# A change to a kernel

A Trainium2 kernel in raw Bass. Each change is traced through the code before it is run; then its result is given, and at the end why.

## The inputs

From the reference program:

~~~python
D_MODEL = 1024
BATCH = 1
SEQ = 256
DEPTH = 1
A_HEADS = 8
A_KV_HEADS = 2
A_HEAD_DIM = 64
IDX_HEADS = 8
IDX_DIM = 64
TOPK_MAX = 256
B_HEADS = 8
B_HEAD_DIM = 64
A_WIDTH = A_HEADS * A_HEAD_DIM
B_WIDTH = B_HEADS * B_HEAD_DIM
MIX_WIDTH = A_WIDTH + B_WIDTH
A_KV_WIDTH = A_KV_HEADS * A_HEAD_DIM
IDX_Q_WIDTH = IDX_HEADS * IDX_DIM
IN_SPLITS = (A_WIDTH, A_KV_WIDTH, A_KV_WIDTH, IDX_Q_WIDTH, IDX_DIM, IDX_HEADS,
             B_WIDTH, B_WIDTH, B_WIDTH, B_HEADS)
IN_COLS = sum(IN_SPLITS)
Q_BLOCK = 128
N_GROUPS = 4
EXPERTS_PER_GROUP = 8
N_EXPERTS = N_GROUPS * EXPERTS_PER_GROUP
TOPK_EXPERT = 2
D_FF_EXPERT = D_MODEL // 4
N_MOD = 6
EPS = 1e-6
HG_HEADS = 4
HG_KDIM = 128
HG_VDIM = 128
HG_WIDTH = HG_HEADS * HG_KDIM
CHUNK = 32
LRU_WIDTH = 512
LRU_BLOCKS = 8
LRU_BLOCK_DIM = LRU_WIDTH // LRU_BLOCKS
CONV_WIDTH = 4
LRU_C = 8.0
D_MIX = HG_WIDTH + LRU_WIDTH
D_IN = 4 * HG_WIDTH + 2 * LRU_WIDTH
D_FF = -(-8 * D_MODEL // (3 * 256)) * 256
def setup_inputs(seed=0):
    out = dict(first_inputs(seed))
    for name, value in second_inputs(seed + 1).items():
        if name != "x":
            out[name + "_2"] = value
    return out
def setup_inputs(seed=0):
    import zlib
    import numpy as np
    out = dict(_drawn_inputs(seed))
    spreads = {}
    factors = {'g_mix': 2.753,
     'g_out_a': 8.0,
     'g_out_b': 8.0,
     'g_ffn': 7.174,
     'b_group': 8.0,
     'b_router': 8.0,
     'g_final': 15.637,
     'mix_norm_w_2': 3.579,
     'hg_norm_w_2': 24.143,
     'lru_ba_2': 55.975,
     'lru_bx_2': 40.81,
     'ffn_norm_w_2': 13.013,
     'final_norm_w_2': 7.468,
     'conv_b_2': 5.985}
    for name, (base, spread) in spreads.items():
        noise = np.random.default_rng([zlib.crc32(name.encode()), seed]).standard_normal(out[name].shape)
        drawn = base * np.exp(spread * noise) if base else spread * noise
        out[name] = __import__('jax').numpy.asarray(drawn.astype(out[name].dtype))
    for name, factor in factors.items():
        out[name] = (out[name] * factor).astype(out[name].dtype)
    return out
~~~

## The kernel

This version passes the check below. Parts that the changes do not touch are left out, as marked.

~~~python
from contextlib import ExitStack
import concourse.bass as bass
from concourse import mybir
F32 = mybir.dt.float32
I32 = mybir.dt.int32
U32 = mybir.dt.uint32
ALU = mybir.AluOpType
ACT = mybir.ActivationFunctionType
AX = mybir.AxisListType
ENG = mybir.EngineType
P = 128
L = 256
BLK = L // P
D = 1024
KT = D // P
EPS = 1e-6
HEADS = 8
HD = 64
SCALE = HD ** -0.5
# ... lines 20 to 22 left out
GROUPS, PER_GROUP = 4, 8
EXPERTS = GROUPS * PER_GROUP
FE = 256
PAIRS = 2 * L
WIN = 64
# ... lines 28 to 30 left out
CHUNK = 32
CHUNKS = L // CHUNK
CONV = 4
# ... lines 34 to 40 stand in the diff
SLOTS = 4
SLOT_F = KT * 776
# ... lines 43 to 56 stand in the diff
         + [("down", c, 1) for c in range(DOWN_N)])
NUMBER = {(kind, c): n for n, (kind, c, _) in enumerate(ORDER)}
ARRIVED = []
_counts = [0] * SLOTS
for _n, (_, _, _dmas) in enumerate(ORDER):
# ... lines 62 to 64 left out
PE_USED = [sum(kind != "ada" for kind, _, _ in ORDER[:n + 1]) for n in range(len(ORDER))]
USED0 = PE_USED[EXPERT0] - 1
assert EXPERTS % SLOTS == 0
PA_ROWS = {}
PB_ROWS = {}
for _rows, _list in ((PA_ROWS, [("c", 8), ("b_ada", 48), ("g_mix", 8), ("g_ffn", 8), ("g_final", 8)]),
                     (PB_ROWS, [("g_out_a", 4), ("g_out_b", 4), ("mix2", 8), ("ffn2", 8), ("final2", 8),
                                ("lb0", 4), ("lb1", 4), ("hg_norm", 1), ("conv_w", 16), ("conv_b", 4),
                                ("lru_ba", 4), ("lru_bx", 4), ("lru_a", 4)])):
    _at = 0
    for _name, _k in _list:
# ... lines 76 to 82 stand in the diff
        self.n = 0
    def up(self, k=1):
        self.n += k
        return self.n
def build(nc, x, c, w_ada, b_ada, g_mix, w_in, b_forget, g_out_a, g_out_b, w_out, g_ffn, w_group,
          b_group, w_router, b_router, w_gate, w_up, w_down, g_final, mix_norm_w_2, w_in_2, hg_lb_2,
          hg_norm_w_2, conv_w_2, conv_b_2, lru_wa_2, lru_ba_2, lru_wx_2, lru_bx_2, lru_a_2, w_out_2,
          ffn_norm_w_2, w_gate_up_2, w_down_2, final_norm_w_2, out):
    with ExitStack() as ctx:
        def sb(name, shape, dt=F32):
            return ctx.enter_context(nc.sbuf_tensor(name, shape, dt))
        def sem(name):
            return ctx.enter_context(nc.semaphore(name))
        ring = sb("ring", [P, SLOTS, SLOT_F])
        xT = sb("xT", [P, KT, L])
        hT = sb("hT", [P, KT, L])
        sq = sb("sq", [P, KT, L])
        mixT = sb("mixT", [P, KT, L])
        tok = sb("tok", [P, BLK, D])
        ident = sb("ident", [P, P])
# ... lines 103 to 105 left out
        parB = sb("parB", [P, PB_N])
# ... lines 107 to 115 left out
        def cut(at, *shape):
            n = 1
            for s in shape:
                n *= s
            v = arena[:, at:at + n]
            if len(shape) == 2:
                v = v.rearrange("p (a b) -> p a b", b=shape[1])
            if len(shape) == 3:
                v = v.rearrange("p (a b c) -> p a b c", b=shape[1], c=shape[2])
            return v
        qA = cut(0, 4, L)
        qI = cut(1024, 4, L)
        qB = cut(2048, 4, L)
        kB = cut(3072, 4, L)
        kA = cut(4096, L)
        kI = cut(4352, L)
        kA_swap = cut(14240, L)
        vA = cut(4608, BLK, 128)
        vB = cut(4864, BLK, 512)
        NK = P + L
        score = cut(5888, NK)
        left = cut(6272, NK)
        relu = cut(6656, 2, NK)
        sel_bias = cut(7424, NK)
# ... lines 140 to 144 left out
        causal = cut(11008, L)
# ... lines 146 to 150 left out
        forget = cut(12960, 3, BLK * 8)
# ... lines 152 to 170 left out
        wr = sb("wr", [P, KT, GROUPS + EXPERTS])
# ... lines 172 to 197 left out
        sqf = sq[:].rearrange("p k t -> p (k t)")
        tokf = tok[:].rearrange("p b d -> p (b d)")
# ... lines 200 to 219 left out
        g_pen = piece(472, BLK, GROUPS)
# ... lines 221 to 232 left out
        t4 = small[:, 16:20]
        u4 = small[:, 20:24]
        t8 = small[:, 24:32]
        m4 = small[:, 32:36]
# ... lines 237 to 244 stand in the diff
        xT_tr, xT_ready = sem("xT_tr"), sem("xT_ready")
        silu_c_ready, ada_done, mod_ready = sem("silu_c_ready"), sem("ada_done"), sem("mod_ready")
        sq_ready = [sem(f"sq_ready{i}") for i in range(7)]
        ssq_ready = [sem(f"ssq_ready{i}") for i in range(7)]
        std_ready = [sem(f"std_ready{i}") for i in range(7)]
        scaled = [sem(f"scaled{i}") for i in range(6)]
# ... lines 251 to 258 stand in the diff
        probs_ready, diag_ready = sem("probs_ready"), sem("diag_ready")
        pt_done, pt_taken, pv_done, pv_taken = sem("pt_done"), sem("pt_taken"), sem("pv_done"), sem("pv_taken")
# ... lines 261 to 267 left out
        k_moved = sem("k_moved")
# ... lines 269 to 283 left out
        gelu_in, gelu_sig, lru_par = sem("gelu_in"), sem("gelu_sig"), sem("lru_par")
# ... lines 285 to 289 left out
        otr_done, otr_taken_a, otr_taken_v, stored = sem("otr_done"), sem("otr_taken_a"), sem("otr_taken_v"), sem("stored")
        block = ctx.enter_context(nc.Block())
# ... lines 292 to 298 stand in the diff
            return weights("ada", ch, KT, ADA_W)
        def slot(n):
            return ring[:, n % SLOTS, :]
        def weights(kind, c, k, n):
            return slot(NUMBER[kind, c])[:, 0:k * n].rearrange("p (k n) -> p k n", n=n)
# ... lines 304 to 308 left out
        def _(sp):
            def free(n):
# ... lines 311 to 317 stand in the diff
                n = NUMBER["ada", c]
                free(n)
                sp.dma_start(weights("ada", c, KT, ADA_W),
                             w_ada[0].rearrange("(k p) n -> p k n", p=P)[:, :, c * ADA_W:(c + 1) * ADA_W]
                             ).then_inc(arrived[n % SLOTS], 16)
# ... lines 323 to 336 stand in the diff
                sp.dma_start(weights("out", ch, KT, 512),
                             w_out[0].rearrange("(k p) n -> p k n", p=P)[:, :, ch * 512:ch * 512 + 512]
                             ).then_inc(arrived[n % SLOTS], 16)
# ... lines 340 to 346 stand in the diff
                    gu_w, dn = expert_weights(s)
                    sp.wait_ge(chunk_used, i * SLOTS + (USED0 + u - SLOTS + 1))
                    e = bass.ds(i * SLOTS + u, 1)
                    sp.dma_start(gu_w[:, 0].rearrange("p k n -> p (k n)"), gate_d[:, e, :].rearrange("p e f -> p (e f)")
                                 ).then_inc(arrived[s], 16)
                    sp.dma_start(gu_w[:, 1].rearrange("p k n -> p (k n)"), up_d[:, e, :].rearrange("p e f -> p (e f)")
                                 ).then_inc(arrived[s], 16)
                    sp.dma_start(dn, down_d[:, e, :, :].rearrange("p e k d -> p (e k) d")
                                 ).then_inc(arrived[s], 16)
            in2 = w_in_2[0].rearrange("(k p) n -> p k n", p=P)
            for ch, parts in enumerate([[(256, 1024)], [(0, 256), (1024, 1536)], [(2048, 2816)],
# ... lines 358 to 361 left out
                for lo, hi in parts:
                    sp.dma_start(w[:, :, at:at + hi - lo], in2[:, :, lo:hi]).then_inc(arrived[n % SLOTS], 16)
# ... lines 364 to 387 left out
            for b in range(BLK):
                sp.wait_ge(otr_taken_a, b + 1)
                sp.wait_ge(otr_taken_v, b + 1)
                sp.dma_start(out[0, b * P:(b + 1) * P, :], tok[:, b, :]).then_inc(stored, 16)
            sp.wait_ge(stored, 16 * BLK)
        @block.gpsimd
        def _(pool):
            step = Count()
            pool.memset(ident[:], 0.0).then_inc(pool_step, 1)
            pool.memset(ones[:], 1.0).then_inc(consts_ready, 1)
            pool.memset(tri[:], 1.0).then_inc(pool_step, 1)
            pool.memset(causal[:], 0.0).then_inc(pool_step, 1)
# ... lines 400 to 405 left out
            pool.affine_select(out=ident[:], in_=ident[:], compare_op=ALU.not_equal, fill=1.0, base=0,
                               pattern=[[-1, P]], channel_multiplier=1).then_inc(consts_ready, 1)
            pool.affine_select(out=tri[:], in_=tri[:], compare_op=ALU.is_ge, fill=0.0, base=0,
                               pattern=[[1, L]], channel_multiplier=-1).then_inc(consts_ready, 1)
            pool.affine_select(out=causal[:, P:L], in_=causal[:, P:L], compare_op=ALU.is_ge, fill=NEG, base=0,
                               pattern=[[-1, P]], channel_multiplier=1).then_inc(consts_ready, 1)
            pool.affine_select(out=head_row[:], in_=head_row[:], compare_op=ALU.is_equal, fill=0.0,
                               base=0, pattern=[[1, HEADS], [0, P]], channel_multiplier=-1
                               ).then_inc(consts_ready, 1)
            pool.affine_select(out=strict[:], in_=strict[:], compare_op=ALU.is_gt, fill=0.0, base=0,
                               pattern=[[1, P]], channel_multiplier=-1).then_inc(consts_ready, 1)
            pool.affine_select(out=in_chunk[:], in_=in_chunk[:], compare_op=ALU.is_ge, fill=0.0, base=0,
                               pattern=[[1, P]], channel_multiplier=-1).then_inc(pool_step, 1)
            pool.wait_ge(pool_step, step.up())
            pool.affine_select(out=in_chunk[:], in_=in_chunk[:], compare_op=ALU.is_ge, fill=0.0, base=0,
                               pattern=[[-CHUNK, P // CHUNK], [0, CHUNK]], channel_multiplier=1
                               ).then_inc(consts_ready, 1)
            pool.memset(reset[:, 0:L:CHUNK], 0.0).then_inc(consts_ready, 1)
            pool.iota(neg_dist[:, 0:P], [[1, P]], base=0, channel_multiplier=-1,
                      allow_small_or_imprecise_dtypes=True).then_inc(consts_ready, 1)
            pool.iota(neg_dist[:, P:NK], [[1, L]], base=-P, channel_multiplier=-1,
# ... lines 427 to 437 stand in the diff
                                   ).then_inc(pool_step, 1)
                for half in (4, 2):
                    pool.wait_ge(pool_step, step.up())
# ... lines 441 to 462 stand in the diff
            pool.memset(y_sb, 0.0).then_inc(pad_ready, 1)
            pool.memset(turned[:, 1, :], 0.0).then_inc(pad_ready, 1)
# ... lines 465 to 468 left out
            for g, w in enumerate((lru_wa_2, lru_wx_2)):
                for odd in range(2):
                    q = slice(64 * odd, 64 * odd + 64)
                    pool.dma_start(gate_w[q, g, :, q], w[0].rearrange("(j o) d e -> o d j e", o=2)[odd]
                                   ).then_inc(lru_there, 16)
        @block.tensor
        def _(pe):
            def chunk_there(kind, c):
                n = NUMBER[kind, c]
                pe.wait_ge(arrived[n % SLOTS], ARRIVED[n])
            def sum_squares(i, bank, col=0, tiles=range(KT), n=L):
# ... lines 480 to 482 left out
                last.then_inc(ssq_ready[i], 1)
            def product(o, w_of, rhs_of, k_n=KT):
                for k in range(k_n):
# ... lines 486 to 494 stand in the diff
                    for b in range(BLK):
# ... lines 496 to 503 stand in the diff
                                     start=True, stop=True)
                last.then_inc(ada_done, 1)
            pe.wait_ge(sq_ready[0], 2)
            sum_squares(0, 6)
            for ch in range(ADA_FIRST):
                ada(ch)
            unit = Count()
            def bank_of_unit():
                u = unit.up() - 1
                if u >= 2:
                    pe.wait_ge(tile_taken, u - 1)
                return ps[:, u % 2, :]
            def features(ch, cols):
                w = weights("in", ch, KT, IN_CHUNKS[ch][1] - IN_CHUNKS[ch][0])
                o = bank_of_unit()
                return product(o[:, 0:L], lambda k: cols(w[:, k, :]), lambda k: hT[:, k, :])
            def tokens(ch, lo, hi, blocks, bias=None):
# ... lines 521 to 539 left out
            pe.wait_ge(tile_taken, 6)
# ... lines 541 to 548 left out
            pe.wait_ge(par_taken, 2)
            pe.wait_ge(k_moved, 16)
# ... lines 551 to 564 left out
            def head(n):
                if n < HEADS:
                    kv, half = n // 4, n % 2
                    q = slice(64 * half, 64 * half + 64)
                    return q, qA[q, n // 2, :], (kA if kv == half else kA_swap)[q, :], vA[:, :, 64 * kv:64 * kv + 64]
                h = n - HEADS
                q = slice(64 * (h % 2), 64 * (h % 2) + 64)
                return q, qB[q, h // 2, :], kB[q, h // 2, :], vB[:, :, h * 64:(h + 1) * 64]
            def attend(n):
                if n < 2 * HEADS:
                    _, q, k, _ = head(n)
                    bank, more = 2 + n % 2, n >= HEADS
                    if n >= 2:
                        pe.wait_ge(logits_taken, n - 1)
                    else:
                        pe.wait_ge(dots_taken, HEADS)
                    for o, qb, keys in ((ps[:, bank, 0:P], 0, slice(0, P)), (ps[:, bank, P:NK], 1, slice(0, L))):
                        last = pe.matmul(o, lhsT=q[:, qb * P:(qb + 1) * P], rhs=k[:, keys], start=True,
                                         stop=not more)
                        if more:
# ... lines 585 to 592 stand in the diff
                        pe.wait_ge(pt_taken, m - 1)
                    for s in range(3):
# ... lines 595 to 602 stand in the diff
                        pe.wait_ge(pv_taken, m // 2)
                    pe.matmul(ps[q, 6, 0:L], lhsT=v[:, 0, :], rhs=probT[:, m % 2, 0:L], start=True, stop=False)
                    pe.matmul(ps[q, 6, P:L], lhsT=v[:, 1, :], rhs=probT[:, m % 2, L:NK], start=False,
# ... lines 606 to 631 stand in the diff
            pe.matmul(ps[:, 7, 64:72], lhsT=tri[:, 0:P], rhs=lf[:, 0, :], start=True, stop=True)
            pe.matmul(ps[:, 7, 72:80], lhsT=ones[:], rhs=lf[:, 0, :], start=True, stop=False)
            pe.matmul(ps[:, 7, 72:80], lhsT=tri[:, 0:P], rhs=lf[:, 1, :], start=False, stop=True)
# ... lines 635 to 650 stand in the diff
            sum_squares(5, 6, L, range(4, 8))
            pe.wait_ge(mix_ready, KT)
            for m in range(KT):
# ... lines 654 to 659 left out
                product(ps[:, m % 4, 0:L], lambda k: w[:, k, i * P:(i + 1) * P],
                        lambda k: mixT[:, k, :]).then_inc(mo_done, 1)
# ... lines 662 to 666 left out
            pe.wait_ge(wr_there, 16 * N_WR)
# ... lines 668 to 830 left out
            for ch in range(CHUNKS - 1):
                b, r = divmod(ch, P // CHUNK)
                rows = slice(CHUNK * r, CHUNK * (r + 1))
# ... lines 834 to 842 left out
            pe.wait_ge(lru_there, 16 * 4)
# ... lines 844 to 869 left out
            for m in range(KT):
# ... lines 871 to 878 left out
                product(ps[:, m % 4, 0:L], lambda k: w[:, k, i * P:(i + 1) * P],
                        lambda k: mixT[:, k, :]).then_inc(mo_done, 1)
# ... lines 881 to 922 left out
            for i in range(4):
                b, half = divmod(i, 2)
                for k in range(4):
                    last = pe.transpose(ps[:, i, k * P:(k + 1) * P], hT[:, 4 * half + k, b * P:(b + 1) * P], ident[:])
                last.then_inc(otr_done, 1)
        @block.scalar
        def _(act):
            def rows(tile, names, name):
                lo, hi = names[name]
# ... lines 932 to 938 stand in the diff
                            ("conv_w", conv_w_2[0].rearrange("w n -> (w n)")), ("conv_b", conv_b_2[0]),
                            ("lru_ba", lru_ba_2[0]), ("lru_bx", lru_bx_2[0]), ("lru_a", lru_a_2[0])):
                act.dma_start(rows(1, PB_ROWS, name), v.rearrange("(k p) -> k p", p=P)).then_inc(par_there, 16)
            act.dma_start(brow[0:1, 0:8], b_forget).then_inc(par_there, 16)
            act.dma_start(brow[0:1, 8:8 + GROUPS], b_group).then_inc(par_there, 16)
            act.dma_start(brow[0:1, 8 + GROUPS:8 + GROUPS + EXPERTS], b_router.rearrange("o g e -> o (g e)")
                          ).then_inc(par_there, 16)
# ... lines 946 to 950 left out
            def std_of(i, n, bank=6, parts=1):
                act.wait_ge(ssq_ready[i], parts)
                act.activation(rstd[:].rearrange("p a t -> p (a t)")[:, 0:parts * L], ps[:, bank, 0:parts * L],
                               ACT.Sqrt, scale=1.0 / n, bias=EPS).then_inc(std_ready[i], 1)
            def add_shift(i, shift):
                for k in range(KT):
                    act.wait_ge(scaled[i], k + 1)
                    act.activation(hT[:, k, :], hT[:, k, :], ACT.Identity, bias=mod[:, shift + k:shift + k + 1]
                                   ).then_inc(h_ready[i], 1)
            act.wait_ge(par_taken, 1)
            act.activation(silu_c[:], parA[:, 0:KT], ACT.Silu).then_inc(silu_c_ready, 1)
            for q, bank in enumerate((0, 1, 4, 5)):
                act.wait_ge(xT_tr, q + 1)
                act.activation(xT[:, 2 * q:2 * q + 2, :], ps[:, bank, :].rearrange("p (k t) -> p k t", k=2),
# ... lines 965 to 974 stand in the diff
            def take(dst, src, scale=1.0):
                u = unit.up() - 1
                act.wait_ge(tile_ready, u + 1)
                act.activation(dst, src(ps[:, u % 2, :]), ACT.Copy, scale=scale).then_inc(tile_taken, 1)
            def whole(o):
                return o[:, 0:L]
            def relu_dots(h):
                act.wait_ge(dots_ready, h + 1)
                if h >= 2:
                    act.wait_ge(score_raw, 2 * (h - 1))
# ... lines 985 to 995 stand in the diff
            for j in range(4):
                if j < 2:
                    relu_dots(4 + 2 * j)
# ... lines 999 to 1004 stand in the diff
                        act.wait_ge(pt_done, n - 1)
                    act.activation(prob[:, n % 2, 0:P], logit[:, n % 2, 0:P], ACT.Exp,
# ... lines 1007 to 1046 stand in the diff
            std_of(1, D)
            act.wait_ge(mod_ready, 2)
            add_shift(1, 24)
            for i in range(4):
                b, half = divmod(i, 2)
                act.wait_ge(htr_done, i + 1)
                act.activation(tok[:, b, :].rearrange("t (j p) -> t j p", j=KT)[:, :, 64 * half:64 * half + 64],
                               ps[:, i, :].rearrange("t (p j) -> t j p", j=KT), ACT.Copy).then_inc(htr_taken_a, 1)
            act.wait_ge(gate_max, 1)
            for b in range(BLK):
                act.activation(g_pen[:, b, :], g8[:, b, 0:GROUPS], ACT.Exp, bias=w_top[:, 0, b:b + 1],
                               accum_out=g_sum[:, b:b + 1]).then_inc(gate_exp, 1)
            act.wait_ge(top_diff, 1)
            act.activation(e_diff, e_diff, ACT.Exp).then_inc(top_exp, 1)
            for j in range(0, KT, 2):
                act.wait_ge(gather_done, j + 1)
                act.activation(xsT[:, j, 0:PAIRS], ps[:, j % 4, :], ACT.Copy).then_inc(gather_taken_a, 1)
            act.wait_ge(lru_par, 2)
            act.activation(t8, t8, ACT.Exp).then_inc(lru_par_a, 1)
            act.activation(t4, t4, ACT.Exp).then_inc(lru_par_a, 1)
            act.wait_ge(lru_par_a, 2)
            act.activation(t4, t4, ACT.Ln, bias=1.0).then_inc(lru_par_a, 1)
            act.wait_ge(windows_ready, 2)
            too_many = act.value_load(flag_i[0:1, 0:1], min_val=0, max_val=1)
            def pair_act(n, u, y_sem, y_count):
# ... lines 1072 to 1075 left out
                act.activation(turned[:, u, :], ps[:, 1, :], ACT.Copy).then_inc(turn_taken, 1)
                act.wait_ge(y_sem, y_count)
                act.activation(y_sb[:, 0:512], ps[:, 2, :], ACT.Copy).then_inc(y_taken_a, 1)
# ... lines 1079 to 1091 left out
            def take2(dst, n=L):
                u = unit2.up() - 1
                act.wait_ge(u2_done, u + 1)
                act.activation(dst, ps[:, u % 4, 0:n], ACT.Copy).then_inc(u2_taken, 1)
# ... lines 1096 to 1107 left out
            act.activation(f_, f_, ACT.Ln).then_inc(f_ln, 1)
# ... lines 1109 to 1111 left out
            act.activation(eb, b_, ACT.Exp).then_inc(decay_ready, 1)
            act.activation(kd, b_, ACT.Exp, scale=-1.0).then_inc(decay_ready, 1)
            take2(lx[:, 1, 4:260])
            act.wait_ge(last_diff, 1)
            act.activation(ks, ks, ACT.Exp).then_inc(last_exp, 1)
# ... lines 1117 to 1120 left out
            for b in range(BLK):
                act.wait_ge(kst_done, b + 1)
                act.activation(ksT[:, b, :], ps[:, 4 + b, :], ACT.Copy).then_inc(kst_taken, 1)
            take2(lg[:, 2, :])
            take2(lg[:, 3, :])
            for g in range(2):
                act.wait_ge(gates_done, g + 1)
                for j in range(4):
                    bias = parB[:, PB_ROWS["lru_bx" if g else "lru_ba"][0] + j:][:, 0:1]
                    act.activation((ig if g else r_)[:, j, :],
                                   ps[:, 4 + 2 * g + j // 2, (j % 2) * L:(j % 2 + 1) * L], ACT.Sigmoid,
                                   bias=bias).then_inc(gates_ready, 1)
# ... lines 1133 to 1135 left out
            act.wait_ge(lru_par, 3)
            for j in range(4):
                act.activation(th[:, j, :], r_[:, j, :], ACT.Tanh, scale=lru_c[:, j:j + 1]).then_inc(decays_ready, 1)
                act.activation(a_[:, j, :], r_[:, j, :], ACT.Exp, scale=lru_nc[:, j:j + 1]).then_inc(decays_ready, 1)
# ... lines 1140 to 1155 left out
            act.activation(b_, ps[:, 6:8, :].rearrange("p a (h t) -> p (a h) t", h=2), ACT.Sqrt, scale=1.0 / P,
                           bias=EPS).then_inc(o_std, 1)
# ... lines 1158 to 1166 left out
            for b in range(BLK):
                act.wait_ge(otr_done, 2 * b + 1)
                act.activation(tok[:, b, 0:512], ps[:, 2 * b, :], ACT.Copy).then_inc(otr_taken_a, 1)
        @block.vector
        def _(ve):
            step = Count()
            def own(k=1):
                ve.wait_ge(dve_step, step.up(k))
# ... lines 1175 to 1183 left out
            def par(tile, names, name, k=None):
                lo, hi = names[name]
# ... lines 1186 to 1202 stand in the diff
                ve.tensor_scalar(part, w[:, 0, :], silu_c[:, 0:1], None, ALU.mult).then_inc(dve_step, 1)
# ... lines 1204 to 1210 stand in the diff
            ve.wait_ge(par_taken, 2)
            ve.wait_ge(ada_done, ADA_FIRST)
            ve.tensor_tensor(mod[:, 0:m0], ps[:, 7, 0:m0], parA[:, b_lo:b_lo + m0], ALU.add).then_inc(mod_ready, 1)
            ve.wait_ge(mod_ready, 1)
            ve.scalar_tensor_tensor(gains[:, 0, :], mod[:, 8:16], 1.0, par(parA, PA_ROWS, "g_mix"), ALU.add,
# ... lines 1216 to 1221 stand in the diff
                if h:
                    ve.wait_ge(score_raw, 2 * h)
                for b in range(BLK):
                    if h == 0:
                        ve.tensor_scalar(score[:, keys[b]], relu[:, 0, keys[b]], iwT[:, b, 0:1], None, ALU.mult
                                         ).then_inc(score_raw, 1)
# ... lines 1228 to 1234 stand in the diff
                    ve.max(top8[:, b, :], src[:, keys[b]]).then_inc(dve_step, 1)
                own(2)
# ... lines 1237 to 1243 stand in the diff
                if n < HEADS:
                    slope = 2.0 ** (-8.0 * (n + 1) / HEADS)
                    ve.scalar_tensor_tensor(with_alibi, neg_dist, slope, ps[:, bank, 0:NK], ALU.mult, ALU.add
                                            ).then_inc(logits_taken, 1)
                    ve.wait_ge(sel_ready, 2)
                    ve.wait_ge(logits_taken, n + 1)
                    ve.tensor_tensor(logit[:, n % 2, :], with_alibi, sel_bias, ALU.add).then_inc(dve_step, 1)
                    own()
                else:
                    h = n - HEADS
                    ve.scalar_tensor_tensor(logit[:, n % 2, 0:P], ps[:, bank, 0:P], cum[:, 0, h:h + 1],
                                            causal[:, P:L], ALU.add, ALU.add).then_inc(dve_step, 1)
                    ve.scalar_tensor_tensor(logit[:, n % 2, P:NK], ps[:, bank, P:NK], cum[:, 1, h:h + 1],
                                            causal[:], ALU.add, ALU.add).then_inc(logits_taken, 1)
# ... lines 1258 to 1271 left out
            for n in range(2 * HEADS + 1):
# ... lines 1273 to 1276 left out
                if n == 0:
                    ve.wait_ge(tile_taken, 13)
                    ve.scalar_tensor_tensor(forget[:, 1, :], forget[:, 0, :], -1.0, forget[:, 0, :], ALU.mult,
                                            ALU.min).then_inc(forget_abs, 1)
                if n == 2:
                    ve.wait_ge(forget_ln, 2)
                    ve.scalar_tensor_tensor(forget[:, 2, :], forget[:, 0, :], 0.0, forget[:, 1, :], ALU.min,
                                            ALU.subtract).then_inc(log_f_ready, 1)
# ... lines 1285 to 1290 left out
            ve.wait_ge(ada_done, ADA_N)
            ve.tensor_tensor(mod[:, m0:48], ps[:, 7, m0:48], parA[:, b_lo + m0:b_lo + 48], ALU.add).then_inc(mod_ready, 1)
# ... lines 1293 to 1300 left out
            for m in range(KT):
                ve.wait_ge(mo_done, m + 1)
                ve.scalar_tensor_tensor(xT[:, m, :], ps[:, m % 4, 0:L], mod[:, 16 + m:17 + m], xT[:, m, :], ALU.mult,
                                        ALU.add).then_inc(mo_taken, 1)
# ... lines 1305 to 1311 left out
            ve.tensor_copy(g8[:, :, 0:GROUPS], logit_r[:, :, 0:GROUPS]).then_inc(dve_step, 1)
            ve.tensor_copy(e_log, logit_r[:, :, GROUPS:nr]).then_inc(dve_step, 1)
# ... lines 1314 to 1328 left out
            ve.tensor_scalar(g_pen, g_one, -1.0, BIG, ALU.add, ALU.mult).then_inc(dve_step, 1)
# ... lines 1330 to 1334 left out
            ve.tensor_tensor(e_3d, e_3d, pen, ALU.add).then_inc(dve_step, 1)
# ... lines 1336 to 1339 left out
            ve.tensor_tensor(e_diff, e_top[:, :, 1], e_top[:, :, 0], ALU.subtract).then_inc(top_diff, 1)
# ... lines 1341 to 1358 left out
            ve.tensor_tensor_scan(upto, ones[:, 0:EXPERTS], counts, 0.0, ALU.mult, ALU.add).then_inc(dve_step, 1)
            own()
            ve.tensor_tensor(starts_f, upto, counts, ALU.subtract).then_inc(dve_step, 1)
            own()
            ve.tensor_tensor(place, ps[:, 5, 0:64].rearrange("p (b e) -> p b e", b=BLK),
                             starts_f.unsqueeze(1).broadcast_to([P, BLK, EXPERTS]), ALU.add).then_inc(dve_step, 1)
# ... lines 1365 to 1405 left out
            def windows(n, u, starts, e, w):
# ... lines 1407 to 1409 left out
                rows = (col_no[:, 0:WIN] if w is None else col_no[:, bass.ds(w * WIN, WIN)])
# ... lines 1411 to 1594 left out
~~~

## The check

Each version is built for the chip and then run in the instruction-level simulator with its race detector on. The run must end, and the outputs must be finite and agree with the reference within bounds. A version can fail by a data race, a semaphore race, a deadlock, NaN or inf, wrong values, a read of memory that it has not written, or a refusal by the build. The simulator fills memory that was never written with NaN and refuses most reads of bytes that still belong to an earlier tile.

## Change 1, to the kernel above

~~~diff
--- before.py
+++ after.py
@@ -34,7 +34,6 @@
 LRU_C = 8.0
 D_FF = 2816
 FT = D_FF // P
-MASKED = -3.0e38
 TAKEN = -3.4e38
 NEG = -1.0e30
 BIG = 3.0e38
@@ -43,14 +42,14 @@
 ADA_W = 768
 ADA_N = 6 * D // ADA_W
 IN_CHUNKS = [(IQ, BQ), (AQ, IQ), (BK + 256, IN_COLS), (BQ, BK + 256)]
-C_IN = ADA_N
 ADA_FIRST = 3
 FFN_STEP = 3
 FFN_N = -(-FT // FFN_STEP)
 DOWN_STEP = 6
 DOWN_N = -(-FT // DOWN_STEP)
-ORDER = ([("ada", c, 1) for c in range(ADA_FIRST)] + [("in", c, 1) for c in range(4)]
-         + [("ada", c, 1) for c in range(ADA_FIRST, ADA_N)] + [("out", c, 1) for c in range(2)]
+ORDER = ([("ada", c, 1) for c in range(ADA_FIRST)]
+         + [(kind, c + (ADA_FIRST if kind == "ada" else 0), 1) for c in range(4) for kind in ("in", "ada")]
+         + [("ada", ADA_N - 1, 1)] + [("out", c, 1) for c in range(2)]
          + [("expert", e, 3) for e in range(EXPERTS)]
          + [("in2", 0, 1), ("in2", 1, 2), ("in2", 2, 1), ("in2", 3, 2)]
          + [("out2", c, 1) for c in range(2)] + [("ffn", c, 2) for c in range(FFN_N)]
@@ -76,7 +75,7 @@
         _rows[_name] = (_at, _at + _k)
         _at += _k
 PA_N = 80
-N_CONST, N_PAR, N_WR = 12, 21, 5
+N_CONST, N_PAR_A, N_PAR, N_WR = 12, 5, 16, 5
 PB_N = 73
 class Count:
     def __init__(self):
@@ -237,8 +236,8 @@
         ps = ctx.enter_context(nc.psum_tensor("ps", [P, 8, 512], F32))
         arrived = [sem(f"arrived{i}") for i in range(SLOTS)]
         chunk_used = sem("chunk_used")
-        ada_used = sem("ada_used")
-        x_there, par_there, wr_there, lru_there = sem("x_there"), sem("par_there"), sem("wr_there"), sem("lru_there")
+        ada_used_v, ada_used_g = sem("ada_used_v"), sem("ada_used_g")
+        x_there, par_a_there, par_there, wr_there, lru_there = sem("x_there"), sem("par_a_there"), sem("par_there"), sem("wr_there"), sem("lru_there")
         consts_ready = sem("consts_ready")
         pool_step, dve_step, act_step = sem("pool_step"), sem("dve_step"), sem("act_step")
         par_tr, par_taken = sem("par_tr"), sem("par_taken")
@@ -251,8 +250,7 @@
         h_ready = [sem(f"h_ready{i}") for i in range(2)]
         tile_ready, tile_taken = sem("tile_ready"), sem("tile_taken")
         dots_ready, dots_taken, relu_used = sem("dots_ready"), sem("dots_taken"), sem("relu_used")
-        score_raw, score_masked = sem("score_raw"), sem("score_masked")
-        sel_raw, sel_ready = sem("sel_raw"), sem("sel_ready")
+        score_raw, sel_ready = sem("score_raw"), sem("sel_ready")
         forget_abs, forget_ln, log_f_ready = sem("forget_abs"), sem("forget_ln"), sem("log_f_ready")
         cum_done, cum_taken = sem("cum_done"), sem("cum_taken")
         logits_done, logits_taken, logits_ready = sem("logits_done"), sem("logits_taken"), sem("logits_ready")
@@ -292,7 +290,15 @@
         def ada_part(ch):
             if ch < ADA_FIRST:
                 return cut(5888 + ch * ADA_W, ADA_W)
-            return tokf[:, (ch % 2) * ADA_W:(ch % 2 + 1) * ADA_W]
+            if ch == ADA_N - 1:
+                return cut(14500, ADA_W)
+            part = tokf if ch < ADA_FIRST + 2 else sqf
+            return part[:, (ch - ADA_FIRST) % 2 * ADA_W:][:, 0:ADA_W]
+        def ada_wait(eng, ch):
+            if ch < ADA_FIRST:
+                eng.wait_ge(ada_used_v, ch + 1)
+            else:
+                eng.wait_ge(ada_used_g, ch - ADA_FIRST + 1)
         def ada_arrived(eng, ch):
             n = NUMBER["ada", ch]
             eng.wait_ge(arrived[n % SLOTS], ARRIVED[n])
@@ -311,7 +317,7 @@
                 if n >= SLOTS:
                     kind, c, _ = ORDER[n - SLOTS]
                     if kind == "ada":
-                        sp.wait_ge(ada_used, c + 1)
+                        ada_wait(sp, c)
                     else:
                         sp.wait_ge(chunk_used, PE_USED[n - SLOTS])
             def load_ada(c):
@@ -323,14 +329,15 @@
             sp.dma_start(tok[:], x[0].rearrange("(b p) d -> p b d", p=P)).then_inc(x_there, 16)
             for ch in range(ADA_FIRST):
                 load_ada(ch)
+            assert ADA_N == ADA_FIRST + len(IN_CHUNKS) + 1
             for ch, (lo, hi) in enumerate(IN_CHUNKS):
                 n = NUMBER["in", ch]
                 free(n)
                 sp.dma_start(weights("in", ch, KT, hi - lo),
                              w_in[0].rearrange("(k p) n -> p k n", p=P)[:, :, lo:hi]
                              ).then_inc(arrived[n % SLOTS], 16)
-            for ch in range(ADA_FIRST, ADA_N):
-                load_ada(ch)
+                load_ada(ADA_FIRST + ch)
+            load_ada(ADA_N - 1)
             for ch in range(2):
                 n = NUMBER["out", ch]
                 free(n)
@@ -340,7 +347,7 @@
             gate_d = w_gate[0].rearrange("e (p k) f -> p e (k f)", k=KT)
             up_d = w_up[0].rearrange("e (p k) f -> p e (k f)", k=KT)
             down_d = w_down[0].rearrange("e (k p) d -> p e k d", p=P)
-            sp.wait_ge(ada_used, ADA_N)
+            ada_wait(sp, ADA_N - 1)
             with sp.Fori(0, EXPERTS // SLOTS) as i:
                 for u in range(SLOTS):
                     s = (EXPERT0 + u) % SLOTS
@@ -427,11 +434,6 @@
                       allow_small_or_imprecise_dtypes=True).then_inc(consts_ready, 1)
             pool.iota(col_no[:], [[1, PAIRS]], base=0, channel_multiplier=0,
                       allow_small_or_imprecise_dtypes=True).then_inc(consts_ready, 1)
-            def behind(t, fill, inc):
-                pool.affine_select(out=t[:, 0:P], in_=t[:, 0:P], compare_op=ALU.is_ge, fill=fill, base=0,
-                                   pattern=[[-1, P]], channel_multiplier=1).then_inc(inc, 1)
-                pool.affine_select(out=t[:, P:NK], in_=t[:, P:NK], compare_op=ALU.is_ge, fill=fill, base=P,
-                                   pattern=[[-1, L]], channel_multiplier=1).then_inc(inc, 1)
             def ada_sum(ch):
                 w = ada_arrived(pool, ch)
                 pool.tensor_tensor(w, w, silu_c[:].unsqueeze(2).broadcast_to([P, KT, ADA_W]), ALU.mult
@@ -441,22 +443,12 @@
                     pool.tensor_tensor(w[:, 0:half, :], w[:, 0:half, :], w[:, half:2 * half, :], ALU.add
                                        ).then_inc(pool_step, 1)
                 pool.wait_ge(pool_step, step.up())
-                if ch >= ADA_FIRST + 2:
-                    pool.wait_ge(ada_done, ch - 1)
-                pool.tensor_tensor(ada_part(ch), w[:, 0, :], w[:, 1, :], ALU.add).then_inc(ada_used, 1)
-            pool.wait_ge(tile_taken, 2)
-            pool.dma_start(kI[64:128, :], kI[0:64, :]).then_inc(k_moved, 16)
-            pool.wait_ge(tile_taken, 7)
-            pool.dma_start(kA_swap[64:128, :], kA[0:64, :]).then_inc(k_moved, 16)
-            pool.dma_start(kA_swap[0:64, :], kA[64:128, :]).then_inc(k_moved, 16)
+                if ch == ADA_FIRST + 2:
+                    pool.wait_ge(ssq_ready[0], 1)
+                pool.tensor_tensor(ada_part(ch), w[:, 0, :], w[:, 1, :], ALU.add).then_inc(ada_used_g, 1)
             pool.wait_ge(xT_tr, 4)
             pool.wait_ge(silu_c_ready, 1)
-            ada_sum(ADA_FIRST)
-            pool.wait_ge(score_raw, 2 * HEADS)
-            behind(score, MASKED, score_masked)
-            pool.wait_ge(sel_raw, 1)
-            behind(sel_bias, NEG, sel_ready)
-            for ch in range(ADA_FIRST + 1, ADA_N):
+            for ch in range(ADA_FIRST, ADA_N):
                 ada_sum(ch)
             pool.wait_ge(mo_taken, KT)
             pool.memset(xsT[:, :, PAIRS:COLS], 0.0).then_inc(pad_ready, 1)
@@ -486,9 +478,8 @@
                     last = pe.matmul(o, lhsT=w_of(k), rhs=rhs_of(k), start=k == 0, stop=k == k_n - 1)
                 return last
             pe.wait_ge(consts_ready, N_CONST)
-            pe.wait_ge(par_there, 16 * N_PAR)
+            pe.wait_ge(par_a_there, 16 * N_PAR_A)
             pe.transpose(ps[:, 2, 0:PA_N], hT[0:PA_N, 0, 0:P], ident[0:PA_N, 0:PA_N]).then_inc(par_tr, 1)
-            pe.transpose(ps[:, 3, 0:PB_N], hT[0:PB_N, 1, 0:P], ident[0:PB_N, 0:PB_N]).then_inc(par_tr, 1)
             pe.wait_ge(x_there, 16)
             for q, bank in enumerate((0, 1, 4, 5)):
                 for k in (2 * q, 2 * q + 1):
@@ -496,8 +487,10 @@
                         at = (k % 2) * L + b * P
                         last = pe.transpose(ps[:, bank, at:at + P], tok[:, b, k * P:(k + 1) * P], ident[:])
                 last.then_inc(xT_tr, 1)
+            pe.wait_ge(par_there, 16 * N_PAR)
+            pe.transpose(ps[:, 3, 0:PB_N], hT[0:PB_N, 1, 0:P], ident[0:PB_N, 0:PB_N]).then_inc(par_tr, 1)
             def ada(ch):
-                pe.wait_ge(ada_used, ch + 1)
+                ada_wait(pe, ch)
                 for i in range(ADA_W // P):
                     m = ch * (ADA_W // P) + i
                     last = pe.matmul(ps[:, 7, m:m + 1], lhsT=ada_part(ch)[:, i * P:(i + 1) * P], rhs=ones[:, 0:1],
@@ -585,8 +578,8 @@
                             last = pe.matmul(o, lhsT=head_row[:, n - HEADS, :], rhs=ncumT[:, keys],
                                              start=False, stop=True)
                     last.then_inc(logits_done, 1)
-                if 1 <= n <= 2 * HEADS:
-                    m = n - 1
+                if 2 <= n <= 2 * HEADS + 1:
+                    m = n - 2
                     bank = 4 + m % 2
                     pe.wait_ge(diag_ready, m + 1)
                     if m >= 2:
@@ -595,8 +588,8 @@
                         last = pe.matmul(ps[:, bank, s * P:(s + 1) * P], lhsT=prob[:, m % 2, s * P:(s + 1) * P],
                                          rhs=diag[:, m % 2, min(s, 1), :], start=True, stop=True)
                     last.then_inc(pt_done, 1)
-                if 2 <= n:
-                    m = n - 2
+                if 3 <= n:
+                    m = n - 3
                     q, _, _, v = head(m)
                     pe.wait_ge(pt_taken, m + 1)
                     if m % 2 == 0 and m:
@@ -606,26 +599,19 @@
                               stop=True).then_inc(pv_done, 1)
             def bq(j):
                 features(3, lambda w: w[:, j * P:(j + 1) * P]).then_inc(tile_ready, 1)
-            pe.wait_ge(k_moved, 48)
-            attend(0)
             chunk_there("in", 2)
             tokens(2, BF - BK - 256, BF - BK - 256 + 8, (0, 1), bias=brow[0:1, 0:8]).then_inc(tile_ready, 1)
             features(2, lambda w: w[:, 0:P]).then_inc(tile_ready, 1)
-            attend(1)
             features(2, lambda w: w[:, P:2 * P]).then_inc(tile_ready, 1)
-            attend(2)
             tokens(2, BV - BK - 256, BF - BK - 256, (0,)).then_inc(tile_ready, 1)
-            attend(3)
             tokens(2, BV - BK - 256, BF - BK - 256, (1,)).then_inc(tile_ready, 1)
             pe.wait_ge(tile_ready, 17)
             pe.sem_inc(chunk_used, 1)
-            attend(4)
+            pe.wait_ge(k_moved, 48)
             chunk_there("in", 3)
-            bq(0)
-            bq(1)
-            attend(5)
-            bq(2)
-            bq(3)
+            for n in range(6):
+                attend(n)
+                bq(n)
             pe.wait_ge(log_f_ready, 1)
             pe.wait_ge(mod_ready, 1)
             lf = forget[:, 2, :].rearrange("p (b h) -> p b h", b=BLK)
@@ -635,16 +621,14 @@
             pe.matmul(ps[0:HEADS, 7, 128:384], lhsT=lf[:, 0, :], rhs=tri[:], start=True, stop=False)
             pe.matmul(ps[0:HEADS, 7, 256:384], lhsT=lf[:, 1, :], rhs=tri[:, 0:P], start=False,
                       stop=True).then_inc(cum_done, 1)
-            attend(6)
-            bq(4)
-            attend(7)
-            bq(5)
             pe.wait_ge(tile_taken, 23)
             pe.sem_inc(chunk_used, 1)
+            attend(6)
+            attend(7)
             pe.wait_ge(cum_taken, 2)
-            for n in range(HEADS, 2 * HEADS + 2):
+            for n in range(HEADS, 2 * HEADS + 3):
                 attend(n)
-                if n % 2 == 0:
+                if n % 2 == 0 and n <= 2 * HEADS:
                     ada(ADA_FIRST + (n - HEADS) // 2)
             pe.wait_ge(sq_ready[5], 2)
             sum_squares(5, 6, 0, range(4))
@@ -932,7 +916,7 @@
                 return hT[lo:hi, tile, 0:P]
             for name, v in (("c", c[0]), ("b_ada", b_ada[0]), ("g_mix", g_mix[0]), ("g_ffn", g_ffn[0]),
                             ("g_final", g_final)):
-                act.dma_start(rows(0, PA_ROWS, name), v.rearrange("(k p) -> k p", p=P)).then_inc(par_there, 16)
+                act.dma_start(rows(0, PA_ROWS, name), v.rearrange("(k p) -> k p", p=P)).then_inc(par_a_there, 16)
             for name, v in (("g_out_a", g_out_a[0]), ("g_out_b", g_out_b[0]), ("mix2", mix_norm_w_2[0]), ("ffn2", ffn_norm_w_2[0]),
                             ("final2", final_norm_w_2), ("lb0", hg_lb_2[0]), ("lb1", hg_lb_2[1]),
                             ("hg_norm", hg_norm_w_2[0]),
@@ -965,10 +949,6 @@
                                ACT.Copy).then_inc(xT_ready, 1)
             squares(0, xT, xT_ready, 2, 4)
             std_of(0, D)
-            act.dma_start(wr[:, :, 0:GROUPS], w_group[0].rearrange("(k p) g -> p k g", p=P)).then_inc(wr_there, 16)
-            for g in range(GROUPS):
-                act.dma_start(wr[:, :, GROUPS + PER_GROUP * g:GROUPS + PER_GROUP * (g + 1)],
-                              w_router[0, g].rearrange("(k p) e -> p k e", p=P)).then_inc(wr_there, 16)
             act.wait_ge(mod_ready, 1)
             add_shift(0, 0)
             unit = Count()
@@ -985,11 +965,16 @@
                 act.activation(relu[:, h % 2, :], ps[:, 2 + h % 2, 0:NK], ACT.Relu).then_inc(dots_taken, 1)
             take(iwT, lambda o: o[:, 0:16].rearrange("p (b h) -> p b h", b=BLK))
             take(kI[0:64, :], lambda o: o[0:64, 0:L])
+            act.wait_ge(tile_taken, 2)
+            act.dma_start(kI[64:128, :], kI[0:64, :]).then_inc(k_moved, 16)
             for j in range(4):
                 take(qI[:, j, :], whole)
             relu_dots(0)
             relu_dots(1)
             take(kA, whole)
+            act.wait_ge(tile_taken, 7)
+            act.dma_start(kA_swap[64:128, :], kA[0:64, :]).then_inc(k_moved, 16)
+            act.dma_start(kA_swap[0:64, :], kA[64:128, :]).then_inc(k_moved, 16)
             relu_dots(2)
             relu_dots(3)
             take(vA, lambda o: o[:, 0:256].rearrange("p (b n) -> p b n", b=BLK))
@@ -999,6 +984,9 @@
                     relu_dots(5 + 2 * j)
                 take(qA[:, j, :], whole, SCALE)
             def attend(n):
+                if n >= 5 and n % 2:
+                    act.wait_ge(pv_done, n - 3)
+                    act.activation(mixT[:, (n - 5) // 2, :], ps[:, 6, 0:L], ACT.Copy).then_inc(pv_taken, 1)
                 if n < 2 * HEADS:
                     act.wait_ge(logits_ready, 2 * (n + 1))
                     if n >= 2:
@@ -1007,40 +995,36 @@
                                    bias=neg_max[:, n, 0:1], accum_out=p_sum[:, n, 0:1]).then_inc(act_step, 1)
                     act.activation(prob[:, n % 2, P:NK], logit[:, n % 2, P:NK], ACT.Exp,
                                    bias=neg_max[:, n, 1:2], accum_out=p_sum[:, n, 1:2]).then_inc(probs_ready, 1)
-                if 1 <= n <= 2 * HEADS:
-                    m = n - 1
+                if 2 <= n <= 2 * HEADS + 1:
+                    m = n - 2
                     act.wait_ge(pt_done, m + 1)
                     if m >= 2:
                         act.wait_ge(pv_done, m - 1)
                     act.activation(probT[:, m % 2, :], ps[:, 4 + m % 2, 0:NK], ACT.Copy).then_inc(pt_taken, 1)
-                if n >= 3 and n % 2:
-                    act.wait_ge(pv_done, n - 1)
-                    act.activation(mixT[:, (n - 3) // 2, :], ps[:, 6, 0:L], ACT.Copy).then_inc(pv_taken, 1)
-            attend(0)
             take(forget[:, 0, :], lambda o: o[:, 0:16])
             take(kB[:, 2, :], whole)
-            attend(1)
             take(kB[:, 3, :], whole)
-            act.wait_ge(forget_abs, 1)
-            act.activation(forget[:, 1, :], forget[:, 1, :], ACT.Exp).then_inc(forget_ln, 1)
-            act.wait_ge(forget_ln, 1)
-            act.activation(forget[:, 1, :], forget[:, 1, :], ACT.Ln, bias=1.0).then_inc(forget_ln, 1)
-            attend(2)
             take(vB[:, 0, :], lambda o: o)
-            attend(3)
             take(vB[:, 1, :], lambda o: o)
-            attend(4)
-            take(qB[:, 0, :], whole, SCALE)
-            take(qB[:, 1, :], whole, SCALE)
-            attend(5)
-            take(qB[:, 2, :], whole, SCALE)
-            take(qB[:, 3, :], whole, SCALE)
-            attend(6)
-            take(kB[:, 0, :], whole)
-            attend(7)
-            take(kB[:, 1, :], whole)
-            for n in range(HEADS, 2 * HEADS + 2):
+            for n in range(6):
                 attend(n)
+                if n < 4:
+                    take(qB[:, n, :], whole, SCALE)
+                else:
+                    take(kB[:, n - 4, :], whole)
+                if n == 1:
+                    act.wait_ge(forget_abs, 1)
+                    act.activation(forget[:, 1, :], forget[:, 1, :], ACT.Exp).then_inc(forget_ln, 1)
+                    act.wait_ge(forget_ln, 1)
+                    act.activation(forget[:, 1, :], forget[:, 1, :], ACT.Ln, bias=1.0).then_inc(forget_ln, 1)
+            for n in range(6, 2 * HEADS + 4):
+                attend(n)
+                if n == HEADS:
+                    act.dma_start(wr[:, :, 0:GROUPS], w_group[0].rearrange("(k p) g -> p k g", p=P)
+                                  ).then_inc(wr_there, 16)
+                    for g in range(GROUPS):
+                        act.dma_start(wr[:, :, GROUPS + PER_GROUP * g:GROUPS + PER_GROUP * (g + 1)],
+                                      w_router[0, g].rearrange("(k p) e -> p k e", p=P)).then_inc(wr_there, 16)
             squares(5, mixT, pv_taken, 4, 8)
             std_of(5, 512, parts=2)
             squares(1, xT, mo_taken, 4, 8)
@@ -1186,17 +1170,6 @@
                 return tile[:, lo:hi] if k is None else tile[:, lo + k:lo + k + 1]
             ve.wait_ge(par_tr, 1)
             ve.tensor_copy(parA[:], ps[:, 2, 0:PA_N]).then_inc(par_taken, 1)
-            ve.wait_ge(par_tr, 2)
-            ve.tensor_copy(parB[:], ps[:, 3, 0:PB_N]).then_inc(par_taken, 1)
-            ve.wait_ge(par_taken, 2)
-            lb0, lb1, lru = par(parB, PB_ROWS, "lb0"), par(parB, PB_ROWS, "lb1"), par(parB, PB_ROWS, "lru_a")
-            ve.tensor_tensor(m4, lb0, lb1, ALU.max).then_inc(dve_step, 1)
-            ve.tensor_scalar(u4, lru, -1.0, 0.0, ALU.mult, ALU.max).then_inc(dve_step, 1)
-            own(2)
-            ve.tensor_tensor(t8[:, 0:4], lb0, m4, ALU.subtract).then_inc(dve_step, 1)
-            ve.tensor_tensor(t8[:, 4:8], lb1, m4, ALU.subtract).then_inc(lru_par, 1)
-            ve.scalar_tensor_tensor(t4, lru, -1.0, lru, ALU.mult, ALU.min).then_inc(lru_par, 1)
-            own()
             ve.wait_ge(silu_c_ready, 1)
             for ch in range(ADA_FIRST):
                 w, part = ada_arrived(ve, ch), ada_part(ch)
@@ -1204,7 +1177,9 @@
                 for k in range(1, KT):
                     own()
                     ve.scalar_tensor_tensor(part, w[:, k, :], silu_c[:, k:k + 1], part, ALU.mult, ALU.add
-                                            ).then_inc(ada_used if k == KT - 1 else dve_step, 1)
+                                            ).then_inc(ada_used_v if k == KT - 1 else dve_step, 1)
+            ve.wait_ge(par_tr, 2)
+            ve.tensor_copy(parB[:], ps[:, 3, 0:PB_N]).then_inc(par_taken, 1)
             rstd_of(0)
             m0 = ADA_FIRST * ADA_W // P
             b_lo = PA_ROWS["b_ada"][0]
@@ -1216,6 +1191,15 @@
                                     ALU.mult).then_inc(dve_step, 1)
             own()
             scale(0, hT, gains[:, 0, :])
+            ve.wait_ge(par_taken, 2)
+            lb0, lb1, lru = par(parB, PB_ROWS, "lb0"), par(parB, PB_ROWS, "lb1"), par(parB, PB_ROWS, "lru_a")
+            ve.tensor_tensor(m4, lb0, lb1, ALU.max).then_inc(dve_step, 1)
+            ve.tensor_scalar(u4, lru, -1.0, 0.0, ALU.mult, ALU.max).then_inc(dve_step, 1)
+            own(2)
+            ve.tensor_tensor(t8[:, 0:4], lb0, m4, ALU.subtract).then_inc(dve_step, 1)
+            ve.tensor_tensor(t8[:, 4:8], lb1, m4, ALU.subtract).then_inc(lru_par, 1)
+            ve.scalar_tensor_tensor(t4, lru, -1.0, lru, ALU.mult, ALU.min).then_inc(lru_par, 1)
+            own()
             keys = (slice(0, P), slice(P, NK))
             for h in range(HEADS):
                 ve.wait_ge(dots_taken, h + 1)
@@ -1228,7 +1212,11 @@
                     else:
                         ve.scalar_tensor_tensor(score[:, keys[b]], relu[:, h % 2, keys[b]], iwT[:, b, h:h + 1],
                                                 score[:, keys[b]], ALU.mult, ALU.add).then_inc(score_raw, 1)
-            ve.wait_ge(score_masked, 2)
+            ve.wait_ge(score_raw, 2 * HEADS)
+            for b in range(BLK):
+                ve.tensor_tensor(score[:, keys[b]], score[:, keys[b]], causal[:, P:L] if b == 0 else causal, ALU.add
+                                 ).then_inc(dve_step, 1)
+            own(2)
             for r in range(TOPK // 8):
                 src = score if r == 0 else left
                 for b in range(BLK):
@@ -1237,7 +1225,11 @@
                 for b in range(BLK):
                     ve.match_replace(left[:, keys[b]], top8[:, b, :], src[:, keys[b]], TAKEN).then_inc(dve_step, 1)
                 own(2)
-            ve.tensor_scalar(sel_bias, left, -3.2e38, NEG, ALU.is_gt, ALU.mult).then_inc(sel_raw, 1)
+            ve.tensor_scalar(sel_bias, left, -3.2e38, NEG, ALU.is_gt, ALU.mult).then_inc(dve_step, 1)
+            own()
+            for b in range(BLK):
+                ve.tensor_tensor(sel_bias[:, keys[b]], sel_bias[:, keys[b]], causal[:, P:L] if b == 0 else causal,
+                                 ALU.add).then_inc(sel_ready, 1)
             def logits(n):
                 ve.wait_ge(logits_done, n + 1)
                 bank = 2 + n % 2
~~~

### Trace

1. Hunks in order.
 - Constants: `MASKED`, `C_IN` go; `ORDER` interleaves "in" and "ada"; `N_PAR` 21 splits into 5 and 16.
 - Semaphores: `ada_used` becomes `ada_used_v`/`ada_used_g`; `par_a_there` added; `score_masked`, `sel_raw` dropped.
 - `ada_part`: chunks 3, 4 in `tokf`, 5, 6 in `sqf`, 7 at arena 14500.
 - SP: interleaved loads.
 - Pool: masking and k moves removed; `ada_sum` runs 3 to 7.
 - PE: PB transpose after the x transposes; attention pipeline one stage deeper; tiles reordered; banks 2 to 7.
 - ACT: k moves, `wr` loads, deeper `attend`.
 - Vector: parB work later; masks by adding `causal`.

2. Load order. `ADA_N` = 6144/768 = 8. The list is ada0-2 (n 0-2), in0 3, ada3 4, in1 5, ada4 6, in2 7, ada5 8, in3 9, ada6 10, ada7 11, out0 12, out1 13, first expert 14. SP issues in the same order. `free` gives: n=4 waits ada_used_v 1; n=7 chunk_used 1; n=8 ada_used_g 1; n=9 chunk_used 2; n=10 g 2; n=11 chunk_used 3; n=12 g 3; n=13 chunk_used 4. For experts `USED0` = 7-1 = 6, so u=0..3 wait chunk_used 3, 4, 5, 6. Slots 2 and 3 last held ada6 and ada7, which `ada_wait(sp, ADA_N - 1)` (g 5) covers; slots 0 and 1 held out0 and out1, covered by 5 and 6.

3. Can the loads deadlock? ada5's own slot wait needs only Pool's ada3, behind in2's wait for `chunk_used` 1. in3 needs in1 used. ada7 needs in2 used, which PE signals before `attend(0)`. PE itself first waits for an ada of Pool at n=8, and through in3's load, which stands behind ada5's in SP's order, already before `attend(0)`. No loop closes.

4. Split semaphores. Vector alone increments `ada_used_v` (3), Pool alone `ada_used_g` (5). `ada_wait` maps chunk 7 to g 5. Within the vector loop there are 7 `dve_step` increments and 7 `own()` per chunk, so the counts balance.

5. Partial sums. `(ch - ADA_FIRST) % 2 * ADA_W` gives 0, 768, 0, 768 for 3..6, inside 2048. tok is overwritten after `xT_tr` 4, when PE has read x. sq: Pool waits `ssq_ready[0]` 1 at chunk 5, after PE read the squares. Does `squares(5, ...)` overwrite sq while PE still reads chunks 5, 6? PE reads them at n=12 and 14; ACT reaches `squares(5` after `pv_done` 16, from PE n=18, and the Trainium skill's TensorE page says matmuls complete in program order. Closed. Dropping the `ada_done` wait is sound, since no part is reused.

6. Chunk 7 occupies arena 14500 to 15268. `kA_swap` ends at 14496, so there is no overlap with it. The arena's declaration and some cuts are left out; neither the size nor another holder can be settled here.

7. Parameters. PA names: 5 DMAs on `par_a_there`. PB names: 13, plus 3 brow DMAs = 16. PA rows lie in hT tile 0, PB rows in tile 1. Vector waits `par_tr` 2 before `scale(0, hT, ...)` overwrites them. `par_taken` 1 is parA and 2 is parB, still in order on vector; dots in bank 3 wait `par_taken` 2. ACT issues all these DMAs before its first wait on `par_taken`, so PE's `par_there` wait is met. The lb block moves whole: 2 increments and `own(2)`, 1 and `own()`.

8. k moves on ACT. `act.wait_ge(tile_taken, 2)` covers kI; 7 covers kA (1 iwT, 2 kI, 3-6 qI, 7 kA). Both sources are ACT-written and the wait is on completion. Can `k_moved` 16 be met by mixed DMAs? The later two are issued after `relu_dots(0)` and `relu_dots(1)`, which need dots. PE waits `k_moved` 16 ahead of the left-out lines that hold the rest of the dots; the printed order has the wait first. PE's 48 wait is the full sum, so it is unambiguous.

9. Masking. Score lies on vector: `score_raw` 16, then two adds and `own(2)`. `causal[:, P:L]` is 128 wide for block 0; `causal`, 256 wide, fits `keys[1]` and is zero in its first half. Vector sees Pool's writes through PE's `consts_ready` 12 and `par_tr`. A masked score becomes -1e30, absorbing the raw value; still above -3.2e38 and below valid ones. If a short row takes masked keys, `left` gives bias 0, and the final causal add restores -1e30; an untaken masked key gets -2e30. Exp gives 0 in both cases. `sel_ready` reaches 2 and `logits` waits 2. Finite and equivalent.

10. Tiles. PE order: iwT, kI, qI x4, kA, vA, qA x4 = 12, then 13 forget, 14, 15 kB, 16, 17 vB, 18-21 qB0-3, 22, 23 kB0-1. ACT takes forget, kB2, kB3, vB0, vB1, then qB0-3 at n 0-3 and kB0, 1 at n 4, 5. These match. `attend(0)` follows unit 17's wait for `tile_taken` 15, so qA (12) and vA are present.

11. Pipeline start. PE n=2: logits(2), pt 0 (diag 1). ACT n=2: `pt_done` 1, exp 2, copy pt 0. PE n=3: pt 1, pv 0 (pt_taken 1). PE n=4: pt 2, pv 1. ACT n=5 waits `pv_done` 2, already from PE n=4, and copies bank 6 to mixT[0]; PE n=5 pv 2 waits `pv_taken` 1. ACT exp(5) waits `pt_done` 4, from PE n=5's pt 3, which precedes pv 2. No cycle.

12. Reuse. prob[n%2] is rewritten after pt n-2 (`pt_done` n-1). probT[m%2] is rewritten after pv m-2 (`pv_done` m-1). pt bank 4+m%2 waits `pt_taken` m-1. Diag's waits are left out, but pt m-2 at PE attend(m) comes before diag m is needed at attend(m+2).

13. Middle. PE waits `log_f_ready` after bq(5): vector n=2 waits `forget_ln` 2, ACT gives it after n=1, needing `forget_abs` from vector n=0 and tile 19 from bq(1), issued before attend(2). Then `tile_taken` 23 needs ACT attend(5), whose logits(5), pt 3 and pv 1 are already issued. Closed. ada(3) in bank 7 follows `cum_taken` 2.

14. End. PE n=17: pt 15, pv 14; n=18: pv 15. ACT n=17: pt 15, mixT[6]; n=19: `pv_done` 16, mixT[7], so `pv_taken` 8. ada at n=8, 10, 12, 14, 16 gives chunks 3..7, `ada_done` 8. `n <= 2 * HEADS` stops n=18. `wr_there` collects 5 DMAs, matching `N_WR`.

15. No fault is found in printed lines. The riskiest new access is sq as Pool's partial-sum store, closed by `pool.wait_ge(ssq_ready[0], 1)` and the `pv_done` 16 chain. The residual doubt is the unseen arena extent at 14500. The forecast is a pass.

Verdict before the run: it passes the check (chance of passing: 82 in 100).

### Result

The version passed the check.

## Why change 1 passed

A near version failed with a semaphore race:

~~~text
SemaphoreRace: Pool (I-221) increments semaphore 105:ada_used from 3 to 4 and is not ordered after SP (I-60)'s wait for it >= 2, which can be met by DVE (I-2913) (incremented it to 2) and also by this update: on hardware the wait may pass after either.
~~~

From that version to this one:

~~~diff
--- before.py
+++ after.py
@@ -237,5 +237,5 @@
         arrived = [sem(f"arrived{i}") for i in range(SLOTS)]
         chunk_used = sem("chunk_used")
-        ada_used = sem("ada_used")
+        ada_used_v, ada_used_g = sem("ada_used_v"), sem("ada_used_g")
         x_there, par_a_there, par_there, wr_there, lru_there = sem("x_there"), sem("par_a_there"), sem("par_there"), sem("wr_there"), sem("lru_there")
         consts_ready = sem("consts_ready")
@@ -295,4 +295,9 @@
             part = tokf if ch < ADA_FIRST + 2 else sqf
             return part[:, (ch - ADA_FIRST) % 2 * ADA_W:][:, 0:ADA_W]
+        def ada_wait(eng, ch):
+            if ch < ADA_FIRST:
+                eng.wait_ge(ada_used_v, ch + 1)
+            else:
+                eng.wait_ge(ada_used_g, ch - ADA_FIRST + 1)
         def ada_arrived(eng, ch):
             n = NUMBER["ada", ch]
@@ -313,5 +318,5 @@
                     kind, c, _ = ORDER[n - SLOTS]
                     if kind == "ada":
-                        sp.wait_ge(ada_used, c + 1)
+                        ada_wait(sp, c)
                     else:
                         sp.wait_ge(chunk_used, PE_USED[n - SLOTS])
@@ -343,5 +348,5 @@
             up_d = w_up[0].rearrange("e (p k) f -> p e (k f)", k=KT)
             down_d = w_down[0].rearrange("e (k p) d -> p e k d", p=P)
-            sp.wait_ge(ada_used, ADA_N)
+            ada_wait(sp, ADA_N - 1)
             with sp.Fori(0, EXPERTS // SLOTS) as i:
                 for u in range(SLOTS):
@@ -441,5 +446,5 @@
                 if ch == ADA_FIRST + 2:
                     pool.wait_ge(ssq_ready[0], 1)
-                pool.tensor_tensor(ada_part(ch), w[:, 0, :], w[:, 1, :], ALU.add).then_inc(ada_used, 1)
+                pool.tensor_tensor(ada_part(ch), w[:, 0, :], w[:, 1, :], ALU.add).then_inc(ada_used_g, 1)
             pool.wait_ge(xT_tr, 4)
             pool.wait_ge(silu_c_ready, 1)
@@ -486,5 +491,5 @@
             pe.transpose(ps[:, 3, 0:PB_N], hT[0:PB_N, 1, 0:P], ident[0:PB_N, 0:PB_N]).then_inc(par_tr, 1)
             def ada(ch):
-                pe.wait_ge(ada_used, ch + 1)
+                ada_wait(pe, ch)
                 for i in range(ADA_W // P):
                     m = ch * (ADA_W // P) + i
@@ -1173,5 +1178,5 @@
                     own()
                     ve.scalar_tensor_tensor(part, w[:, k, :], silu_c[:, k:k + 1], part, ALU.mult, ALU.add
-                                            ).then_inc(ada_used if k == KT - 1 else dve_step, 1)
+                                            ).then_inc(ada_used_v if k == KT - 1 else dve_step, 1)
             ve.wait_ge(par_tr, 2)
             ve.tensor_copy(parB[:], ps[:, 3, 0:PB_N]).then_inc(par_taken, 1)
~~~

The likeliest break was two engines counting on one semaphore. Vector adds up chunks 0 to 2 in the line ending `.then_inc(ada_used_v if k == KT - 1 else dve_step, 1)`; Pool adds up chunks 3 to 7 in `.then_inc(ada_used_g, 1)`. In the printed code Pool starts after `xT_tr` 4, `silu_c_ready` 1 and its own chunk's arrival; no printed wait puts its first increment after SP's waits for 2 and 3 on vector's count, or after the vector increments to 2 and 3 that those waits count.

The near version had both engines on `ada_used`. Its message names the pair: Pool raises `ada_used` from 3 to 4, not ordered after SP's wait for >= 2, which DVE's increment to 2 or Pool's could meet. In the printed order the load that reuses ada1's slot, behind SP's wait for 2, is the second "in" chunk, issued after Pool's chunk 3 load, so Pool may finish chunk 3 before that wait has passed.

`ada_wait` keeps it right: chunks below `ADA_FIRST` wait on `ada_used_v` for `ch + 1`, the others on `ada_used_g` for `ch - ADA_FIRST + 1`. Each semaphore then has one incrementing engine, which counts its chunks in order. The rule that a wait must not be reachable by one increment and also, in its place, by another that is not ordered after the wait comes from the message.

The trace in hindsight. Step 4 decided it: vector alone raises `ada_used_v` to 3, Pool alone `ada_used_g` to 5. Incomplete in step 2: "n=7 chunk_used 1; n=8 ada_used_g 1". With 4 slots n=5 and n=6 also wait, for `ada_used_v` 2 and 3; the step left these out, though n=5 is the very wait of the message, but its printed values hold. Step 5's "tok is overwritten after `xT_tr` 4" holds. The diag reuse in step 12 and the dots' order in step 8 rested on left-out lines, as did the arena extent in step 6; the pass settles these for the simulator, and the chip was not run.

To carry over. When a change lets a second engine increment a semaphore earlier, check every wait on it for an increment by the other engine that nothing orders after that wait or after the increments that the wait counts; one semaphore per incrementing engine, with each wait mapped to its engine, closed it here.
